# A change to a kernel

A Trainium2 kernel in raw Bass. Each change is traced through the code before it is run; then its result is given, and at the end why.

## The inputs

From the reference program:

~~~python
D_MODEL = 2048
BATCH = 1
SEQ = 512
DEPTH = 2
DEC_BATCH = 8
DEC_SEQ = 4
PAST_LEN = 1024
PAGE_SIZE = 128
N_A_LAYERS = DEPTH // 2
N_B_LAYERS = DEPTH - N_A_LAYERS
D_RNN = (D_MODEL * 5) // 4
LRU_BLOCK = 256
N_LRU_BLOCKS = D_RNN // LRU_BLOCK
CONV_W = 4
LRU_C = 8.0
HEAD_DIM = 128
N_HEADS = D_MODEL // HEAD_DIM
KV_HEADS = 4
GROUP = N_HEADS // KV_HEADS
ATT_WIDTH = N_HEADS * HEAD_DIM
KV_WIDTH = KV_HEADS * HEAD_DIM
Q_BLOCK = 128
LOGIT_BIAS_INIT = -8.0
EPS = 1e-6
kernel_name = "yoco_rglru_stickbreaking_step"
~~~

The reference program's inputs, by name, type and shape:

~~~text
x_prompt: float32 [1, 512, 2048]
x_sample: float32 [8, 4, 2048]
cache_k: float32 [80, 128, 4, 128]
cache_v: float32 [80, 128, 4, 128]
state_conv: float32 [8, 1, 3, 2560]
state_h: float32 [8, 1, 2560]
page_table: int32 [8, 8]
g_pre: float32 [2, 2048]
g_post: float32 [2, 2048]
a_w_in: float32 [1, 2048, 5120]
a_conv_w: float32 [1, 4, 2560]
a_conv_b: float32 [1, 2560]
a_w_r: float32 [1, 10, 256, 256]
a_b_r: float32 [1, 2560]
a_w_i: float32 [1, 10, 256, 256]
a_b_i: float32 [1, 2560]
a_lambda: float32 [1, 2560]
a_w_out: float32 [1, 2560, 2048]
kv_norm: float32 [2048]
w_k: float32 [2048, 512]
w_v: float32 [2048, 512]
b_w_in: float32 [1, 2048, 4096]
b_logit: float32 [1, 16]
b_w_out: float32 [1, 2048, 2048]
~~~

## The kernel

This version passes the check below. Parts that the changes do not touch are left out, as marked.

~~~python
from contextlib import ExitStack
import concourse.bass as bass
# ... lines 3 to 8 stand in the diff
P = 128
D = 2048
KD = D // P
SEQ = 512
NB, NT = 8, 4
NS = NB * NT
TOK = SEQ + NS
HALF = TOK // 2
RNN = 2560
KR = RNN // P
BLK = 256
NBLK = RNN // BLK
CW = 4
SW = CW - 1
LRU_C = 8.0
DH = 128
NH, NKV, GRP = 16, 4, 4
KVW = NKV * DH
PAGE = 128
NPAGE = 8
EPS = 1e-6
SCALE = DH ** -0.5
UT = 8
ROW_CW, ROW_CB, ROW_BR, ROW_BI, ROW_LAM, ROW_SC, ROW_SH = 0, 4, 5, 6, 7, 8, 8 + NB * SW
CROWS = ROW_SH + NB
# ... lines 34 to 39 stand in the diff
B_TILES = (8, 8, 4)
B_FIRST = ((0, 0), (0, 1), (1, 0), (1, 1), (0, 2), (1, 2))
B0 = A_UNITS
D0 = B0 + 3 * KD
E0 = D0 + 2 * (2 * NKV + 2 * NH)
E_FULL, E_SPLIT = KD - 6, 6
EH0 = E0 + 2 * E_FULL
H_UNITS = 4 * E_SPLIT
UNITS = EH0 + H_UNITS
SB0 = 4 * NBLK
SD0 = SB0 + KD
SE0 = SD0 + 2 * NKV + 2 * NH
SH0 = SE0 + E_FULL
RESIDUAL_AT = [2 * E_SPLIT + 2 + o * 9 // KD for o in range(KD)]
STEPS_A = 2 + 2 + 2 + 2 * 4 + 2 * 3
HEAD_STRIPS = 3 + GRP
STRIPS = [strip for k in range(NKV)
          for strip in [("k", k, 0), ("v", k, 0), ("q", k, 0), ("gate", k, 0)] + [("q", k, g) for g in range(1, GRP)]]
STRIPS += [("gate", k, g) for k in range(NKV) for g in range(1, GRP)]
# ... lines 59 to 63 left out
for a_ in range(4 * NH):
    STEPS_AT.setdefault(FIRST_STEP + 2 * HEAD_STRIPS * (a_ // 16) + STEP_UNITS[a_ % 16], []).append((a_ // 16, a_ // 4 % GRP, a_ % 4))
TURN_AT = {4: 0, **{FIRST_STEP - 1 + 2 * HEAD_STRIPS * k: k for k in range(1, NKV)}}
# ... lines 67 to 71 left out
        self.eng, self.sem, self.origin, self.local = eng, sem, 0, 0
    def done(self, ins):
        ins.then_inc(self.sem, 1)
        self.local += 1
        self.eng.wait_ge(self.sem, self.origin + self.local)
    def loop(self, i, first, per):
        self.start, self.per = self.origin + self.local, per
        self.origin, self.local = (i - first) * per + self.start, 0
    def leave(self, rounds):
        assert self.local == self.per, self.local
        self.origin, self.local = self.start + rounds * self.per, 0
def build(nc, a, out):
    ctx = ExitStack()
    with ctx:
        def sem(name):
            return ctx.enter_context(nc.semaphore(name))
# ... lines 88 to 94 stand in the diff
                offset = at[0]
                at[0] += (size + 31) // 32 * 32
            return nc.alloc_sbuf_tensor_at(name, list(shape), dt, offset=offset), offset
        U, U_AT = sb("U", [P, 40, TOK], F32R)
        Y, Y_AT = sb("Y", [P, KR, TOK])
        raw, _ = sb("raw", [P, 2, UT, P])
        WS, _ = sb("WS", [P, 2, 2, UT, P], F32R)
        GW, GW_AT = sb("GW", [P, 2, 2, BLK])
        GWS, GWS_AT = sb("GWS", [P, 2, 2, 2, BLK], F32R)
        T, T_AT = sb("T", [P, 12, 572])
        RS, _ = sb("RS", [P, TOK])
        CH, CH_AT = sb("CH", [P, KR, CROWS])
        C8, _ = sb("C8", [P, 2, KR])
        SM, _ = sb("SM", [P, 8, KR])
        GN, _ = sb("GN", [P, KD, 5])
        SO, SO_AT = sb("SO", [P, KR, SCOLS])
# ... lines 111 to 117 stand in the diff
        VST, _ = sb("VST", [P, KVW])
        PT, _ = sb("PT", [1, NB * NPAGE], I32)
        KVP = [sb("KVP0", [P, 4, SEQ], F32R, offset=GWS_AT)[0], sb("KVP1", [P, 4, SEQ], F32R, offset=Y_AT + KD * TOK * 4)[0]]
        KPG = [sb("KPG0", [P, 4, KVW], offset=GWS_AT)[0], sb("KPG1", [P, 4, KVW], offset=U_AT + 2 * KD * TOK * 4)[0]]
        VPG, _ = sb("VPG", [P, 4, KVW], offset=U_AT + 2 * KD * TOK * 4 + 4 * KVW * 4)
        KPT, _ = sb("KPT", [P, 4, KVW], offset=Y_AT + KD * TOK * 4)
        WPT, _ = sb("WPT", [P, 2, SEQ], offset=GW_AT)
        RUN, _ = sb("RUN", [P, SEQ], offset=CH_AT)
        NEW, _ = sb("NEW", [P, KR * SCOLS], offset=SO_AT)
        YO, _ = sb("YO", [P, 3, D], offset=U_AT)
        YO0, _ = sb("YO0", [P, 2, D], offset=U_AT + 2 * KD * TOK * 4)
        RAW2, _ = sb("RAW2", [P, 2, UT, P], offset=GWS_AT)
        WS2, _ = sb("WS2", [P, 2, UT, P], F32R, offset=Y_AT + KD * TOK * 4)
        WS3, _ = sb("WS3", [P, 2, UT, P], F32R, offset=T_AT + 8 * 572 * 4)
        WSX, _ = sb("WSX", [P, 2, 2, UT, P], F32R, offset=U_AT + 32 * TOK * 4)
        SSQ, _ = sb("SSQ", [P, 4, 5])
        RT, _ = sb("RT", [P, 5, 5])
        xin, _ = sb("xin", [P, 5, D], offset=Y_AT)
        prow, _ = sb("prow", [CROWS, RNN], offset=GW_AT)
        grow, _ = sb("grow", [5, D], offset=U_AT + 20 * TOK * 4)
        srow, _ = sb("srow", [SCOLS, RNN], offset=GW_AT)
        PS = ctx.enter_context(nc.psum_tensor("PS", [P, 2, 2, 512], F32))
        Z = ctx.enter_context(nc.psum_tensor("Z", [P, 2, 2, 512], F32))
# ... lines 141 to 149 left out
        x1_kept = sem("x1_kept")
        w_fold = sem("w_fold")
        k_high = sem("k_high")
        k_low = sem("k_low")
        v_high = sem("v_high")
        v_low = sem("v_low")
        kv_t = sem("kv_t")
        kv_t_out = sem("kv_t_out")
        k_stored = sem("k_stored")
        v_stored = sem("v_stored")
        q_high = sem("q_high")
        q_low = sem("q_low")
        sgb_ready = sem("sgb_ready")
        silu_done = sem("silu_done")
        qk_done = sem("qk_done")
        z_abs = sem("z_abs")
# ... lines 166 to 178 stand in the diff
        o_out = sem("o_out")
        y2_high = sem("y2_high")
        y2_low = sem("y2_low")
        y_sum = sem("y_sum")
        yt_done = sem("yt_done")
        yt_out = sem("yt_out")
        first_stored = sem("first_stored")
        half_in = [sem("half_in0"), sem("half_in1")]
        keys_in = [sem("keys_in0"), sem("keys_in1")]
        values_in = sem("values_in")
        last_values_in = sem("last_values_in")
        kp_t = sem("kp_t")
        kp_even = sem("kp_even")
        kp_odd = sem("kp_odd")
        kp_used = sem("kp_used")
        d_mask = sem("d_mask")
# ... lines 195 to 225 left out
        ident = sem("ident")
# ... lines 227 to 280 left out
        def query(k, b):
            return QS[:, k * P + b * GRP * NT:k * P + b * GRP * NT + QW]
# ... lines 283 to 300 left out
        def y_slot(kt, part):
            if kt < 2:
                return 36 + 2 * kt + part
            return kt - 2 + KD * part if kt < 2 + KD else 32 + 2 * (kt - 2 - KD) + part
        FIRST_Q = (2 * P, 2 * P, P, 0)
# ... lines 306 to 312 left out
        def _(sp):
# ... lines 314 to 374 left out
            def load_d(n):
# ... lines 376 to 379 left out
                else:
                    col = (k * GRP + g) * DH + (D if kind == "gate" else 0)
# ... lines 382 to 481 left out
            sp.wait_ge(stored, 64 + 128)
            sp.wait_ge(first_stored, 32)
            sp.wait_ge(k_stored, NKV * 32)
            sp.wait_ge(v_stored, NKV * 32)
        @block.gpsimd
        def _(pool):
            steps = Steps(pool, pool_step)
            steps.done(pool.memset(IDN[:], 0.0))
            pool.affine_select(out=IDN[:], in_=IDN[:], compare_op=ALU.not_equal, fill=1.0, base=0,
                               pattern=[[-1, P]], channel_multiplier=1).then_inc(ident, 1)
            pool.memset(ONE[:], 1.0).then_inc(ones, 1)
            tri = T[:, 10, 0:2 * P].rearrange("p (a n) -> p a n", a=2)
            steps.done(pool.memset(tri, 1.0))
            pool.affine_select(out=tri[:, 0], in_=tri[:, 0], compare_op=ALU.is_gt, fill=0.0, base=0,
                               pattern=[[-1, P]], channel_multiplier=1)
# ... lines 497 to 505 stand in the diff
                pool.wait_ge(unit_in[slot], of * 8 + 16 * (m // 2 + 1))
                g = GN[:, slot * UT:(slot + 1) * UT, gain:gain + 1].to_broadcast([P, UT, P])
                pool.tensor_tensor(raw[:, slot], raw[:, slot], g, ALU.mult).then_inc(w_fold, 1)
            def add_square(n, par, norm_no, first):
                pool.wait_ge(x_sq, n + 1)
                sq = T[:, 4 + par, 0:TOK]
                if first:
                    if norm_no:
                        pool.wait_ge(ms_done, norm_no)
                    ins = pool.tensor_copy(T[:, 6, 0:TOK], sq)
                else:
                    pool.wait_ge(sq_sum, n)
                    ins = pool.tensor_tensor(T[:, 6, 0:TOK], T[:, 6, 0:TOK], sq, ALU.add)
                ins.then_inc(sq_sum, 1)
            for f in range(KD):
# ... lines 521 to 538 left out
            for n in range(2, D_UNITS):
                fold(0, D0 + n, n % 2, G_KV if STRIPS[n // 2][0] in "kv" else G_PRE1)
                if n % (2 * HEAD_STRIPS) == 10 and n < 2 * HEAD_STRIPS * NKV:
# ... lines 542 to 545 left out
                if n == 2 * HEAD_STRIPS * NKV:
                    pool.wait_ge(stored, 64)
                    steps.done(pool.memset(ROWS, 1.0))
                    pool.affine_select(out=ROWS.rearrange("p (x t) -> p x t", t=NT), in_=ROWS.rearrange("p (x t) -> p x t", t=NT),
                                       compare_op=ALU.is_gt, fill=0.0, base=1, pattern=[[0, P // NT], [1, NT]],
# ... lines 551 to 565 left out
            for hs in range(2 * E_SPLIT):
# ... lines 567 to 570 left out
                pool.tensor_tensor(T[:, 6, cols], T[:, 6, cols], T[:, 4 + hs % 2, cols], ALU.add).then_inc(sq_sum, 1)
# ... lines 572 to 575 left out
        def _(pe):
            def three_pass(psum, w_hi, w_lo, x_hi, x_lo, first, last):
                pe.matmul(psum, w_hi, x_hi, start=first, stop=False)
                pe.matmul(psum, w_hi, x_lo, start=False, stop=False)
                return pe.matmul(psum, w_lo, x_hi, start=False, stop=last)
            def unit(m, slot, s, tiles, hi_of, lo_of, first, last, wait_tile=None, at_tile=None):
                pe.wait_ge(w_low, m + 1)
                for c, kt in enumerate(tiles):
                    if at_tile is not None:
                        at_tile(c)
                    if wait_tile is not None:
                        wait_tile(kt)
                    for h in range(2):
                        cols = slice(h * HALF, (h + 1) * HALF)
                        ins = three_pass(PS[:, s % 2, h, 0:HALF], WS[:, slot, 0, c, :], WS[:, slot, 1, c, :],
                                         U[:, hi_of(kt), cols], U[:, lo_of(kt), cols],
                                         first and c == 0, last and c == len(tiles) - 1)
                ins.then_inc(unit_done, 1)
                if at_tile is not None:
# ... lines 595 to 599 left out
            pe.wait_ge(ident, 1)
            pe.wait_ge(gains_in, 16 * 3)
            for t in range(KD):
                ins = pe.transpose(PS[:, 1, 0, t * 5:(t + 1) * 5], grow[:, t * P:(t + 1) * P], IDN[0:5, 0:5])
            ins.then_inc(rows_t, 1)
            def turn_x(f):
# ... lines 606 to 609 left out
                for t in range(4):
                    pe.transpose(Z[:, f % 2, 0, t * P:(t + 1) * P], xin[:, t, f * P:(f + 1) * P], IDN[:])
                if f == 0:
                    pe.wait_ge(x_in_s, 16)
                pe.transpose(Z[:, f % 2, 1, 0:NS], xin[0:NS, 4, f * P:(f + 1) * P], IDN[0:NS, 0:NS]).then_inc(x_t, 1)
                if f in ROW_TILES:
                    pe.wait_ge(rows_in, 16 * 7)
                    for t in range(10):
                        n = ROW_TILES.index(f) * 10 + t
                        ins = pe.transpose(Z[:, f % 2, 1, NS + t * CROWS:NS + (t + 1) * CROWS], prow[:, n * P:(n + 1) * P],
                                           IDN[0:CROWS, 0:CROWS])
                    ins.then_inc(rows_t, 1)
            def first_tile(kt, strips=(0, 1)):
# ... lines 623 to 629 left out
                for s in strips:
                    for h in range(2):
                        cols = slice(h * HALF, (h + 1) * HALF)
                        ins = three_pass(PS[:, s, h, 0:HALF], w[:, s, 0, kt % UT, :], w[:, s, 1, kt % UT, :],
                                         U[:, kt, cols], U[:, KD + kt, cols], kt == 0, kt == KD - 1)
# ... lines 635 to 653 left out
            def square_sum(o):
# ... lines 655 to 657 left out
                for h in range(2):
                    ins = pe.matmul(Z[:, 0, h, 0:HALF], ONE[:], T[:, 4 + o % 2, h * HALF:(h + 1) * HALF],
                                    start=o == 0, stop=o == KD - 1, skip_group_check=True)
# ... lines 661 to 664 left out
            def block_a(i, first):
# ... lines 666 to 673 left out
                for o in range(2):
                    for g in range(2):
# ... lines 676 to 678 left out
                        for k in range(2):
                            for h in range(2):
                                cols = slice(h * HALF, (h + 1) * HALF)
                                ins = three_pass(Z[:, g, h, 0:HALF], GWS[:, 0, g, k, o * P:(o + 1) * P],
                                                 GWS[:, 1, g, k, o * P:(o + 1) * P],
                                                 U[:, 32 + 2 * k, cols], U[:, 33 + 2 * k, cols], k == 0, k == 1)
# ... lines 685 to 706 left out
            for n in range(5):
                if n >= 2:
                    pe.wait_ge(st_out, n - 1)
                for t in range(4):
                    ins = pe.transpose(Z[0:SCOLS, 1, n % 2, t * P:(t + 1) * P], SO[:, 4 * n + t, :], IDN[:])
                ins.then_inc(st_t, 1)
            pe.wait_ge(sq_sum, KD)
            norm_sums(1, T[:, 6, 0:TOK])
            zs, later_sum, o_sum = Z[:, 0], Z[:, 1, 0], Z[:, 1, 1]
            def qk(k, g, s):
                n = k * 16 + 4 * g + s
                q0, j = FIRST_Q[s], 3 - s
                if s == 0:
                    pe.wait_ge(q_low, k * GRP + (g + 1))
                    if g == 0:
                        pe.wait_ge(k_low, k + 1)
# ... lines 723 to 730 stand in the diff
                pe.wait_ge(sp_low, n + 1)
                if n:
                    pe.wait_ge(arg_ready, n)
                pe.matmul(later_sum[:, q0:SEQ], TRI[:, 0, :], U[:, 36, q0:SEQ], start=s == 0, stop=False, skip_group_check=True)
                pe.matmul(later_sum[:, q0:SEQ], TRI[:, 0, :], U[:, 37, q0:SEQ], start=False, stop=s == 3,
                          skip_group_check=True).then_inc(later_done, 1)
            def rest(k, g, s):
                q0 = FIRST_Q[s]
                pe.wait_ge(arg_ready, k * 16 + 4 * g + s + 1)
                pe.matmul(later_sum[:, q0:SEQ], TRI[:, 1, :], U[:, 36, q0:SEQ], start=False, stop=False, skip_group_check=True)
                pe.matmul(later_sum[:, q0:SEQ], TRI[:, 1, :], U[:, 37, q0:SEQ], start=False, stop=False,
                          skip_group_check=True).then_inc(rest_done, 1)
            def pv(k, g, s):
                q0, j = FIRST_Q[s], 3 - s
                pe.wait_ge(at_low, k * 16 + 4 * g + s + 1)
                if s == 0:
                    if g == 0:
                        pe.wait_ge(v_low, k + 1)
                    if k or g:
                        pe.wait_ge(o_out, k * GRP + g)
                o = o_sum[:, q0:SEQ]
                hi, lo = KVP[k % 2][:, 2, j * P:(j + 1) * P], KVP[k % 2][:, 3, j * P:(j + 1) * P]
                pe.matmul(o, hi, U[:, 38, q0:SEQ], start=s == 0, stop=False, skip_group_check=True)
                pe.matmul(o, hi, U[:, 39, q0:SEQ], start=False, stop=False, skip_group_check=True)
                pe.matmul(o, lo, U[:, 38, q0:SEQ], start=False, stop=s == 3, skip_group_check=True).then_inc(pv_done, 1)
            def turn_kv(k, which):
# ... lines 757 to 764 left out
                for j in range(4):
                    pe.transpose(zs[:, 0, j * P:(j + 1) * P], T[:, 6 + which, j * P:(j + 1) * P], IDN[:])
                pe.transpose(zs[0:NS, 1, 0:P], T[:, 6 + which, SEQ:TOK], IDN[:]).then_inc(kv_t, 1)
# ... lines 768 to 772 left out
            def step_after(k, g, s):
# ... lines 774 to 777 left out
                elif k:
                    pv(k - 1, GRP - 1, 3)
                later(k, g, s)
            def attention(n, c):
# ... lines 782 to 794 left out
                if n == TAIL and c == 3:
                    pv(NKV - 1, GRP - 1, 3)
            def key_turn(j, i):
# ... lines 798 to 802 left out
                for k in range(NKV):
                    ins = pe.transpose(KT[:, k * P:(k + 1) * P], KPG[j % 2][:, i, k * DH:(k + 1) * DH], IDN[:])
                ins.then_inc(kp_t, 1)
            def scores(j, i):
# ... lines 807 to 810 left out
                for k in range(NKV):
# ... lines 812 to 814 left out
            def weights_turn(j):
                pe.wait_ge(d_exp, j + 2)
                pe.wait_ge(d_wt_out, event(j))
                for i in range(4):
                    ins = pe.transpose(WT[:, i * P:(i + 1) * P], DW[j % 2][:, i * P:(i + 1) * P], IDN[:])
                ins.then_inc(d_wt, 1)
            def new_weights_turn(h):
# ... lines 822 to 826 left out
                for i in range(4):
                    b = 4 * h + i
                    ins = pe.transpose(WT[0:NS, i * P:(i + 1) * P], WNEW[:, b * NS:(b + 1) * NS], IDN[:])
                ins.then_inc(d_wt, 1)
            def weigh(e, i, v, first, last):
                for k in range(NKV):
                    ins = pe.matmul(OS[k * QW:(k + 1) * QW, i * P:(i + 1) * P], WPT[:, e % 2, i * P + k * QW:i * P + (k + 1) * QW],
                                    v[:, k * DH:(k + 1) * DH], start=first and i == 0, stop=last and i == 3, skip_group_check=True)
# ... lines 835 to 854 left out
            def new_scores():
                pe.wait_ge(strip_out, SD0 + HEAD_STRIPS * NKV)
                pe.wait_ge(z_out, NH * 4)
                pe.wait_ge(d_rows, 1)
                pe.transpose(SC[:, NS:NS + 1 + NT], ROWS, IDN[0:1 + NT, 0:1 + NT]).then_inc(d_rows_t, 1)
                for b in range(NB):
                    for k in range(NKV):
# ... lines 862 to 904 left out
            def sums_turn(h):
# ... lines 906 to 910 left out
                for i in range(4):
                    ins = pe.transpose((KT, SC)[h][:, i * P:(i + 1) * P], OE[h][:, i * P:(i + 1) * P], IDN[:])
                ins.then_inc(d_turned, 1)
            def first_half(u, h, at_tile=None):
# ... lines 915 to 921 left out
                for c in range(UT):
                    kt = u * UT + c
                    if at_tile is not None:
                        at_tile(c)
                    pe.wait_ge(y2_low, kt + 1)
                    ins = three_pass(PS[:, 0, h, 0:HALF], WS[:, u, 0, c, :], WS[:, u, 1, c, :], U[:, x_hi(kt), cols],
                                     U[:, x_lo(kt), cols], kt == 0, kt == KD - 1)
# ... lines 929 to 945 left out
            def half_unit(v):
# ... lines 947 to 952 left out
                for c in range(UT):
                    kt = u * UT + c
                    ins = three_pass(PS[:, o % 2, h, 0:HALF], parts[:, 0, c, :], parts[:, 1, c, :],
                                     U[:, x_hi(kt), half(h)], U[:, x_lo(kt), half(h)], kt == 0, kt == KD - 1)
# ... lines 957 to 966 left out
            def turn_out(h, o):
# ... lines 968 to 971 left out
                for t in range(2):
                    c = (2 * h + t) * P
                    ins = pe.transpose(Z[:, 1, o % 2, t * P:(t + 1) * P], Y[:, o, c:c + P], IDN[:])
                if h == 1:
                    ins = pe.transpose(Z[0:NS, 0, o % 2, 0:P], Y[:, o, SEQ:TOK], IDN[:])
# ... lines 977 to 994 left out
        def _(act):
            def high(m, slot, n, tiles=UT, done=None, folded=False):
                act.wait_ge(unit_done, m - 1 if done is None else done)
# ... lines 998 to 1021 left out
            def x_split(f):
                act.wait_ge(x_out, f + 1)
                nc.scalar.activation(U[:, f, :], T[:, f % 4, 0:TOK], ACT.Copy,
# ... lines 1025 to 1068 left out
            def y_split(kt):
# ... lines 1070 to 1074 left out
                nc.scalar.activation(U[:, y_slot(kt, 0), :], Y[:, kt, :], ACT.Copy).then_inc(y_high, 1)
            def block_a(i, first, last=False):
                for s in range(8):
# ... lines 1078 to 1090 left out
                    if s in (3, 5):
                        j = (s - 3) // 2
                        act.wait_ge(xc_ready, i * 2 + (j + 1))
                        nc.scalar.activation(U[:, 32 + 2 * j, :], T[:, 2 + j, 0:TOK], ACT.Copy).then_inc(xc_high, 1)
# ... lines 1095 to 1139 left out
                square(i * 2 + 1, 1, y_one(Y[:, bass.ds(i * 2 + 1, 1), :]))
            pair_b(0, True, False)
            with act.Fori(1, KD // 2 - 1) as i:
                pair_b(i, False, False)
            pair_b(KD // 2 - 1, False, True)
            root(1)
            high(D0 + 1, 1, (D0 + 1) // 2, folded=True)
            for o in range(KD):
                act.wait_ge(x1_sum, o + 1)
                nc.scalar.activation(U[:, o, :], Y[:, o, :], ACT.Copy).then_inc(x1_high, 1)
                square(KD + o, o % 2, Y[:, o, :])
                if o == UT + 2:
                    high(D0 + 2, 0, 0, folded=True)
            root(2)
            def exp_logits(k, g, s):
                n = k * 16 + 4 * g + s
# ... lines 1156 to 1162 stand in the diff
                act.wait_ge(z_abs, n + 1)
                steps.done(nc.scalar.activation(T[:, 1, q], T[:, 1, q], ACT.Exp, scale=-1.0))
                nc.scalar.activation(T[:, 1, q], T[:, 1, q], ACT.Ln, bias=1.0).then_inc(l_ready, 1)
            def exp_arg(k, g, s):
                n = k * 16 + 4 * g + s
                q = slice(FIRST_Q[s], SEQ)
                act.wait_ge(arg_ready, n + 1)
                if n:
                    act.wait_ge(at_low, n)
                nc.scalar.activation(T[:, 4, q], T[:, 3, q], ACT.Exp).then_inc(at_exp, 1)
# ... lines 1173 to 1179 stand in the diff
            def sp_split(k, g, s):
                n = k * 16 + 4 * g + s
                q = slice(FIRST_Q[s], SEQ)
                act.wait_ge(sp_ready, n + 1)
                if s:
                    act.wait_ge(rest_done, k * 12 + 3 * g + s)
                elif n:
                    act.wait_ge(later_done, n)
                nc.scalar.activation(U[:, 36, q], T[:, 2, q], ACT.Copy).then_inc(sp_high, 1)
            def turned(k, which):
                act.wait_ge(kv_t, k * 2 + (which + 1))
                if k:
                    act.wait_ge(v_stored if which else k_stored, k * 32)
                nc.scalar.activation(T[:, 9 + which, 0:SEQ], Z[:, 0, 0, :], ACT.Copy)
                small = VST[0:NS, k * DH:(k + 1) * DH] if which else T[0:NS, 11, 0:DH]
                nc.scalar.activation(small, Z[0:NS, 0, 1, 0:P], ACT.Copy).then_inc(kv_t_out, 1)
            def v_split(k):
# ... lines 1197 to 1199 left out
                nc.scalar.activation(KVP[k % 2][:, 2, :], T[:, 10, 0:SEQ], ACT.Copy).then_inc(v_high, 1)
            def k_split(k):
# ... lines 1202 to 1204 left out
                if k >= 2:
                    act.wait_ge(qk_done, 16 * (k - 1))
                nc.scalar.activation(KVP[k % 2][:, 0, :], T[:, 6, 0:SEQ], ACT.Copy).then_inc(k_high, 1)
            def q_split(i, k, g):
                act.wait_ge(strip_out, SD0 + i + 1)
                if k or g >= 2:
                    act.wait_ge(qk_done, k * 16 + 4 * (g - 1))
                nc.scalar.activation(U[:, 32 + 2 * (g % 2), 0:SEQ], T[:, 5, 0:SEQ], ACT.Copy).then_inc(q_high, 1)
            def gate_sigmoid(i, k, g):
# ... lines 1214 to 1217 left out
                src = T[:, 6, 0:TOK] if g else Y[:, k * GRP, :]
# ... lines 1219 to 1221 left out
            def step(k, g, s):
                before = (k, g, s - 1) if s else (k, g - 1, 3) if g else (k - 1, GRP - 1, 3) if k else None
                if before:
                    exp_arg(*before)
                if s == 0:
                    exp_logits(k, g, 0)
                if before:
                    at_split(*before)
# ... lines 1230 to 1244 left out
            def keep_logs(j):
# ... lines 1246 to 1248 left out
                else:
                    act.wait_ge(v_stored if j else k_stored, NKV * 32)
# ... lines 1251 to 1267 left out
            def y2_split(o):
                act.wait_ge(unit_done, E0 - 1 if o < UT else E0)
                act.wait_ge(silu_done, GATES.index((o // GRP, o % GRP)) + 1)
                nc.scalar.activation(U[:, o, 0:SEQ], Y[:, o, 0:SEQ], ACT.Copy).then_inc(y2_high, 1)
            act.wait_ge(bias_in, 16)
            for n in range(D_UNITS):
# ... lines 1274 to 1302 left out
                if n == TAIL:
                    exp_arg(NKV - 1, GRP - 1, 3)
                    at_split(NKV - 1, GRP - 1, 3)
# ... lines 1306 to 1330 left out
            gate_sigmoid(D_UNITS // 2 - 1, NKV - 1, GRP - 1)
# ... lines 1332 to 1337 left out
            nc.scalar.activation(U[:, 0:KD, SEQ:TOK], Y[:, 0:KD, SEQ:TOK], ACT.Copy).then_inc(y2_new_high, 1)
# ... lines 1339 to 1394 left out
        def _(dve):
            steps = Steps(dve, dve_step)
            V = nc.vector
            def low(m, slot, tiles=UT):
                dve.wait_ge(w_high, m + 1)
                V.tensor_tensor(WS[:, slot, 1, 0:tiles, :], raw[:, slot, 0:tiles, :],
                                WS[:, slot, 0, 0:tiles, :].bitcast(F32), ALU.subtract).then_inc(w_low, 1)
# ... lines 1402 to 1404 left out
            def first_rest(m):
                dve.wait_ge(w_high, m + 1)
                ws = (WS, WSX)[m // 2 % 2] if m < 4 else WS
                V.tensor_tensor(ws[:, m % 2, 1], raw[:, m % 2], ws[:, m % 2, 0].bitcast(F32), ALU.subtract).then_inc(w_low, 1)
# ... lines 1409 to 1421 left out
            def x_rest(f):
                dve.wait_ge(x_high, f + 1)
                V.scalar_tensor_tensor(U[:, KD + f, :], T[:, f % 4, 0:TOK], GN[:, f, G_PRE0:G_PRE0 + 1],
                                       U[:, f, :].bitcast(F32), ALU.mult, ALU.subtract).then_inc(x_low, 1)
            ms, y, r, t = (RT[:, n, :] for n in range(4))
            for f in range(KD):
# ... lines 1428 to 1432 left out
                if f == KD - 2:
                    dve.wait_ge(ssq_done, 20)
                    steps.done(V.tensor_tensor(SSQ[:, 0:2, :], SSQ[:, 0:2, :], SSQ[:, 2:4, :], ALU.add))
                    steps.done(V.tensor_tensor(ms, SSQ[:, 0, :], SSQ[:, 1, :], ALU.add))
                    V.tensor_scalar(ms, ms, 1.0 / D, EPS, ALU.mult, ALU.add).then_inc(ms_out, 1)
# ... lines 1438 to 1441 left out
            steps.done(V.tensor_scalar(t, t, -0.5, 1.5, ALU.mult, ALU.add))
            steps.done(V.tensor_tensor(r, r, t, ALU.mult))
            for n in range(4):
                V.tensor_scalar(T[:, 6, n * P:(n + 1) * P], IDN[:], r[:, n:n + 1], None, ALU.mult)
            V.tensor_scalar(T[0:NS, 7, 0:NS], IDN[0:NS, 0:NS], r[0:NS, 4:5], None, ALU.mult).then_inc(diag_ready, 1)
# ... lines 1447 to 1452 left out
            def norm(k, between=None):
                ms, y, t = T[:, 7, 0:TOK], T[:, 8, 0:TOK], T[:, 9, 0:TOK]
                dve.wait_ge(ms_done, k + 1)
                V.tensor_scalar(halves(ms), Z[:, 0, :, 0:HALF], 1.0 / D, EPS, ALU.mult, ALU.add).then_inc(ms_out, 1)
                dve.wait_ge(ms_root, k + 1)
                steps.done(V.reciprocal(RS[:], y))
                if between is not None:
# ... lines 1460 to 1462 left out
                steps.done(V.tensor_scalar(t, t, -0.5, 1.5, ALU.mult, ALU.add))
# ... lines 1464 to 1468 left out
            def branch(i, j):
# ... lines 1470 to 1483 left out
                V.tensor_scalar(xc[:, 0:SEQ], xp[:, 0:SEQ], param(i, j, 0), param(i, j, ROW_CB), ALU.mult, ALU.add)
                steps.done(V.tensor_scalar(xcs, smp[:, :, 0:NT], param(i, j, 0), param(i, j, ROW_CB), ALU.mult, ALU.add))
                for k in range(1, CW):
                    V.scalar_tensor_tensor(xc[:, 0:SEQ], xp[:, k:k + SEQ], param(i, j, k), xc[:, 0:SEQ], ALU.mult, ALU.add)
                    ins = V.scalar_tensor_tensor(xcs, smp[:, :, k:k + NT], param(i, j, k), xcs, ALU.mult, ALU.add)
# ... lines 1489 to 1505 left out
            def one_minus_a2(i):
                dve.wait_ge(decay, i * 4 + 4)
                for j in range(2):
# ... lines 1509 to 1511 left out
                    V.scalar_tensor_tensor(q, q, 1.0, T[:, 8 + j, 0:TOK], ALU.add, ALU.mult).then_inc(q_ready, 1)
            def recur(i, j):
# ... lines 1514 to 1521 left out
                steps.done(V.tensor_tensor(b0, b0, SM[:, 5, 0:NB], ALU.add))
                steps.done(V.tensor_tensor_scan(h, av, b, 0.0, ALU.mult, ALU.add))
# ... lines 1524 to 1527 left out
            def decay_rates():
                dve.wait_ge(lam_abs, 1)
                e, s_, s2, q = (SM[:, n, :] for n in (1, 2, 3, 4))
                steps.done(V.tensor_scalar(s_, e, 2.0, None, ALU.add))
# ... lines 1532 to 1535 left out
                for n in (17, 15, 13, 11, 9, 7, 5, 3):
                    steps.done(V.scalar_tensor_tensor(q, q, 1.0 / n, s2, ALU.add, ALU.mult))
                steps.done(V.scalar_tensor_tensor(q, q, 1.0, s_, ALU.add, ALU.mult))
                steps.done(V.tensor_scalar(s2, CH[:, :, ROW_LAM], -1.0, 0.0, ALU.mult, ALU.max))
                steps.done(V.scalar_tensor_tensor(s_, q, 2.0, s2, ALU.mult, ALU.add))
                steps.done(V.tensor_scalar(C8[:, 0, :], s_, -LRU_C, None, ALU.mult))
                steps.done(V.tensor_scalar(C8[:, 1, :], s_, LRU_C, None, ALU.mult))
            def y_rest(kt):
                dve.wait_ge(y_high, kt + 1)
                V.tensor_tensor(U[:, y_slot(kt, 1), :], Y[:, kt, :], U[:, y_slot(kt, 0), :].bitcast(F32),
                                ALU.subtract).then_inc(y_low, 1)
            def block_a(i, first, last=False):
                for s in range(8):
# ... lines 1549 to 1559 left out
                    if s == 1:
                        dve.wait_ge(gw_high, i + 1)
                        V.tensor_tensor(GWS[:, 1], GW[:], GWS[:, 0].bitcast(F32), ALU.subtract).then_inc(gw_low, 1)
# ... lines 1563 to 1568 left out
                    if s == 5:
                        for j in range(2):
                            dve.wait_ge(xc_high, i * 2 + (j + 1))
                            V.tensor_tensor(U[:, 33 + 2 * j, :], T[:, 2 + j, 0:TOK], U[:, 32 + 2 * j, :].bitcast(F32),
                                            ALU.subtract).then_inc(xc_low, 1)
# ... lines 1574 to 1623 left out
            norm(1)
            low(D0 + 1, 1)
            def residual(o, gain, done):
                steps.done(V.scalar_tensor_tensor(Y[:, o, :], Y[:, o, :], GN[:, o, gain:gain + 1], RS[:], ALU.mult, ALU.mult))
                turn = o // 4 + (1 if done is x1_sum else 5)
                dve.wait_ge(x_back[o % 4], 16 * turn)
                V.tensor_tensor(Y[:, o, :], Y[:, o, :], T[:, o % 4, 0:TOK], ALU.add).then_inc(done, 1)
            def x1_rest(o):
                dve.wait_ge(x1_high, o + 1)
                V.tensor_tensor(U[:, KD + o, :], Y[:, o, :], U[:, o, :].bitcast(F32), ALU.subtract).then_inc(x1_low, 1)
            for o in range(KD):
                residual(o, G_POST0, x1_sum)
                if o:
                    x1_rest(o - 1)
                if o == UT + 4:
                    low(D0 + 2, 0)
# ... lines 1640 to 1657 stand in the diff
                V.tensor_tensor(U[:, 37, q], T[:, 2, q], U[:, 36, q].bitcast(F32), ALU.subtract).then_inc(sp_low, 1)
# ... lines 1659 to 1669 stand in the diff
                V.tensor_tensor(U[:, 39, q], T[:, 4, q], U[:, 38, q].bitcast(F32), ALU.subtract).then_inc(at_low, 1)
            def head_out(k, g):
                dve.wait_ge(pv_done, k * 16 + 4 * g + 4)
                y = Y[:, k * GRP + g, 0:SEQ]
                if g:
                    V.tensor_copy(y, o_sum).then_inc(o_out, 1)
                else:
                    V.tensor_tensor(y, y, o_sum, ALU.mult).then_inc(o_out, 1)
            def strip(i):
                kind, k, g = STRIPS[i]
                ps = PS[:, i % 2]
                dve.wait_ge(unit_done, D0 + 2 * i + 2)
                if kind == "q":
                    V.tensor_tensor(T[:, 5, 0:HALF], ps[:, 0, 0:HALF], RS[:, 0:HALF], ALU.mult)
                    V.tensor_tensor(T[:, 5, HALF:SEQ], ps[:, 1, 0:SEQ - HALF], RS[:, HALF:SEQ], ALU.mult)
                    qs = QS[:, k * P:(k + 1) * P].rearrange("p (b g t) -> p b g t", b=NB, g=GRP)[:, :, g, :]
# ... lines 1686 to 1688 left out
                if kind == "gate":
                    if g:
                        dve.wait_ge(kv_t, 2 * NKV)
                        dve.wait_ge(silu_done, GATES.index((k, g)))
                    to = T[:, 6, 0:TOK] if g else Y[:, k * GRP, :]
# ... lines 1694 to 1701 left out
            def silu(k, g):
                n = GATES.index((k, g))
                dve.wait_ge(sgb_ready, n + 1)
                y = Y[:, k * GRP + g, :]
# ... lines 1706 to 1710 left out
                else:
                    V.tensor_tensor(y, y, T[:, 8, 0:TOK], ALU.mult).then_inc(silu_done, 1)
                    dve.wait_ge(silu_done, n + 1)
            def q_rest(k, g):
                dve.wait_ge(q_high, k * GRP + g + 1)
                V.tensor_tensor(U[:, 33 + 2 * (g % 2), 0:SEQ], T[:, 5, 0:SEQ],
                                U[:, 32 + 2 * (g % 2), 0:SEQ].bitcast(F32), ALU.subtract).then_inc(q_low, 1)
            def k_rest(k):
                dve.wait_ge(k_high, k + 1)
                V.tensor_tensor(KVP[k % 2][:, 1, :], T[:, 6, 0:SEQ], KVP[k % 2][:, 0, :].bitcast(F32), ALU.subtract).then_inc(k_low, 1)
            def v_rest(k):
                dve.wait_ge(v_high, k + 1)
                V.tensor_tensor(KVP[k % 2][:, 3, :], T[:, 10, 0:SEQ], KVP[k % 2][:, 2, :].bitcast(F32), ALU.subtract).then_inc(v_low, 1)
            def step(k, g, s, next_unit):
                before = (k, g, s - 1) if s else (k, g - 1, 3) if g else (k - 1, GRP - 1, 3) if k else None
                if before:
# ... lines 1727 to 1734 stand in the diff
                if before:
                    at_rest(*before)
                sp_rest(k, g, s)
            def key_copy(c):
                dve.wait_ge(kp_t, c + 1)
                if c >= 4:
                    dve.wait_ge(kp_used, c - 3)
                V.tensor_copy(KPT[:, c % 4, :], KT).then_inc(kp_odd, 1)
            def new_rows():
                dve.wait_ge(d_mask, 1)
                for n in range(2):
                    ins = V.tensor_copy(ROWS[0:1].rearrange("p (k n g t) -> p n k g t", k=NKV, n=2, g=GRP)[:, n],
                                        BIAS[0:1, :].rearrange("p (k g) -> p k g", g=GRP).unsqueeze(3).to_broadcast([1, NKV, GRP, NT]))
                ins.then_inc(d_rows, 1)
            def new_logits():
# ... lines 1750 to 1753 left out
                V.tensor_scalar(new_z, SC[:, 0:NS], SCALE, LBIAS, ALU.mult, ALU.add).then_inc(d_zout, 1)
            def new_tokens():
# ... lines 1756 to 1759 left out
                steps.done(V.scalar_tensor_tensor(new_sp, new_z, 0.0, new_l, ALU.max, ALU.add))
                V.memset(later_[:, :, NT - 1], 0.0)
                steps.done(V.tensor_tensor(new_rest, new_z, new_sp, ALU.subtract))
                steps.done(V.tensor_tensor(sp_, sp_, earlier, ALU.mult))
                for t in range(NT - 2, -1, -1):
                    steps.done(V.tensor_tensor(later_[:, :, t], later_[:, :, t + 1], sp_[:, :, t + 1], ALU.add))
                V.tensor_tensor(new_sum, later_[:, :, 0], sp_[:, :, 0], ALU.add)
                V.tensor_tensor(new_arg, new_rest, new_later, ALU.subtract).then_inc(d_arg, 1)
# ... lines 1768 to 1772 left out
            def logits(j):
# ... lines 1774 to 1776 left out
                V.tensor_scalar(DZ[j % 2], SC, SCALE, LBIAS, ALU.mult, ALU.add).then_inc(d_zout, 1)
            def run_sums(j):
                dve.wait_ge(d_zout, j + 2)
                dve.wait_ge(d_l, j + 2)
                if j == 0:
                    dve.wait_ge(k_stored, NKV * 32)
                steps.done(V.scalar_tensor_tensor(DL[j % 2], DZ[j % 2], 0.0, DL[j % 2], ALU.max, ALU.add))
                last = by_sequence(DL[j % 2], 4)[:, :, PAGE - 1]
                carry = new_sum[:, j // 2:j // 2 + 4] if j % 8 == 0 else by_sequence(DI[(j - 1) % 2], 4)[:, :, 0]
                steps.done(V.tensor_tensor(last, last, carry, ALU.add))
                V.tensor_tensor_scan(DI[j % 2][:, ::-1], RUN[:, ::-1], DL[j % 2][:, ::-1], 0.0, ALU.mult, ALU.add).then_inc(d_scan, 1)
                dve.wait_ge(d_scan, j + 1)
                V.tensor_tensor(DZ[j % 2], DZ[j % 2], DI[j % 2], ALU.subtract).then_inc(d_arg, 1)
            def y2_rest(o):
                dve.wait_ge(y2_high, o + 1)
                V.tensor_tensor(U[:, KD + o, 0:SEQ], Y[:, o, 0:SEQ], U[:, o, 0:SEQ].bitcast(F32), ALU.subtract).then_inc(y2_low, 1)
            dve.wait_ge(bias_in, 16)
            dve.wait_ge(masks, 1)
            for n in range(D_UNITS):
                j = n - PAGES_AT
                if n == 4:
                    dve.wait_ge(x1_kept, 16 * KD)
                kind, k, g = STRIPS[n // 2 - 1] if n >= 2 and n % 2 == 0 else (None, 0, 0)
                if kind:
                    strip(n // 2 - 1)
                next_unit = n + 1 if 3 <= n < D_UNITS - 1 else None
                for t, step_ in enumerate(STEPS_AT.get(n, ())):
                    step(*step_, next_unit if t == 0 else None)
                if kind == "q":
                    q_rest(k, g)
                if kind == "k":
                    k_rest(k)
                if n - 1 in TURN_AT:
# ... lines 1810 to 1816 stand in the diff
                if n == TAIL + 1:
                    head_out(NKV - 1, GRP - 1)
                if j == 0:
                    new_logits()
                if 0 <= j < NHALF:
                    key_copy(4 * j + 1)
                if j == 0:
                    new_tokens()
                    new_weights()
                if 1 <= j <= NHALF:
                    run_sums(j - 1)
                if n == D_UNITS - 1:
                    low(E0, 0)
                elif next_unit is not None and n not in STEPS_AT:
                    low(D0 + next_unit, next_unit % 2)
                if n % 2 and n >= 3 and STRIPS[n // 2 - 1][0] == "gate":
# ... lines 1833 to 1843 left out
            silu(NKV - 1, GRP - 1)
            for o in range(UT, KD):
                y2_rest(o)
            for h in range(2):
                dve.wait_ge(silu_done, NH)
                dve.wait_ge(d_turned, h + 1)
                for k in range(NKV):
                    n0 = SEQ + 4 * h * NT
                    y = Y[:, k * GRP:(k + 1) * GRP, n0:n0 + 4 * NT].rearrange("p g (b t) -> p g b t", t=NT)
                    o = (KT, SC)[h].rearrange("p (b k r) -> p k b r", b=4, k=NKV)[:, k, :, 0:GRP * NT]
# ... lines 1854 to 1857 left out
            V.tensor_tensor(U[:, KD:2 * KD, SEQ:TOK], Y[:, 0:KD, SEQ:TOK], U[:, 0:KD, SEQ:TOK].bitcast(F32),
                            ALU.subtract).then_inc(y2_new, 1)
# ... lines 1860 to 1873 left out
            def half_norm(h):
                hms, hy, hr, ht = (RT[:, n, 0:3] for n in range(4))
                dve.wait_ge(ms_done, 4 + 2 * h)
                V.tensor_scalar(hms, Z[:, 0, 0, 0:3], 1.0 / D, EPS, ALU.mult, ALU.add).then_inc(ms_out, 1)
# ... lines 1878 to 1881 left out
                steps.done(V.tensor_scalar(ht, ht, -0.5, 1.5, ALU.mult, ALU.add))
                steps.done(V.tensor_tensor(hr, hr, ht, ALU.mult))
                for n in range(2):
                    V.tensor_scalar(T[:, 7, n * P:(n + 1) * P], IDN[:], hr[:, n:n + 1], None, ALU.mult)
                V.tensor_scalar(T[:, 7, 2 * P:HALF], IDN[:, P - HALF % P:P], hr[:, 2:3], None, ALU.mult).then_inc(diag_ready, 1)
# ... lines 1887 to 1889 left out
            def half_residual(h, o):
# ... lines 1891 to 1893 left out
                V.tensor_tensor(y, y, T[:, o % 4, half(h)], ALU.add).then_inc(y_sum, 1)
            def half_low(v):
                dve.wait_ge(w_high, EH0 + v + 1)
                parts = half_parts(v)
                V.tensor_tensor(parts[:, 1], half_raw(v), parts[:, 0].bitcast(F32), ALU.subtract).then_inc(w_low, 1)
# ... lines 1899 to 1919 left out
_OUTS = [(1, SEQ, D), (NB, NT, D), (1, 1, SW, RNN), (1, 1, RNN), (1, SEQ, NKV, DH), (1, SEQ, NKV, DH),
         (NB, 1, SW, RNN), (NB, 1, RNN), (NB, NT, NKV, DH), (NB, NT, NKV, DH)]
# ... lines 1922 to 1937 left out
~~~

## The check

Each version is built for the chip and then run in the instruction-level simulator with its race detector on. The run must end, and the outputs must be finite and agree with the reference within bounds. A version can fail by a data race, a semaphore race, a deadlock, NaN or inf, wrong values, a read of memory that it has not written, or a refusal by the build. The simulator fills memory that was never written with NaN and refuses most reads of bytes that still belong to an earlier tile. The race detector takes semaphore waits and drains, with what follows from them, as order. Queue order serves between TensorE's matmuls and transposes, except in the row-tile case below; on another engine it does not order a compute instruction's write after an earlier compute instruction's read, whatever the distance. It also counts as data races, when nothing orders them, two engines on one PSUM bank and 32-partition quadrant, reads included; two matmuls from different row tiles of one tiling mode into one bank and quadrant; and two Pool instructions in which different Q7 cores both read or both write the same 16 partitions, the cores being counted from each operand's start partition. A wait on an engine's compute instruction covers its earlier compute instructions. Most reads of SBUF or PSUM bytes last written under another tensor's name are refused, padding included.

## Change 1, to the kernel above

~~~diff
--- before.py
+++ after.py
@@ -3,6 +3,7 @@
 from concourse import mybir
 F32 = mybir.dt.float32
 F32R = mybir.dt.float32r
+BF16 = mybir.dt.bfloat16
 I32 = mybir.dt.int32
 ALU = mybir.AluOpType
 ACT = mybir.ActivationFunctionType
@@ -34,6 +35,7 @@
 ST_CP, ST_HP, ST_CS, ST_HS = 0, SW, SW + 1, SW + 1 + NB * SW
 SCOLS = ST_HS + NB
 G_PRE0, G_PRE1, G_POST0, G_POST1, G_KV = range(5)
+HIDDEN = -2.0 ** 90
 XPW = SW + SEQ + NB * (SW + NT)
 XPS = SW + SEQ
 A_UNITS = 8 * NBLK
@@ -88,7 +90,7 @@
         base = (nc.sbuf_base + 31) // 32 * 32 if isinstance(nc.sbuf_base, int) else 0
         at = [base]
         def sb(name, shape, dt=F32, offset=None):
-            size = 4
+            size = 2 if dt is BF16 else 4
             for n in shape[1:]:
                 size *= n
             if offset is None:
@@ -111,7 +113,8 @@
         IDN, _ = sb("IDN", [P, P])
         ONE, _ = sb("ONE", [P, P])
         TRI, _ = sb("TRI", [P, 2, P], F32R)
-        MSK, _ = sb("MSK", [P, 2 * P])
+        HIDE, _ = sb("HIDE", [P, 2 * P], BF16)
+        IDR, _ = sb("IDR", [P, P], BF16)
         BIAS, _ = sb("BIAS", [P, NH])
         QS, _ = sb("QS", [P, NH * NS + GRP * NT])
         KST, _ = sb("KST", [P, NKV, NS])
@@ -166,13 +169,13 @@
         z_out = sem("z_out")
         l_ready = sem("l_ready")
         sp_ready = sem("sp_ready")
+        logs_ready = sem("logs_ready")
         sp_high = sem("sp_high")
         sp_low = sem("sp_low")
         later_done = sem("later_done")
         arg_ready = sem("arg_ready")
         rest_done = sem("rest_done")
         at_exp = sem("at_exp")
-        at_masked = sem("at_masked")
         at_high = sem("at_high")
         at_low = sem("at_low")
         pv_done = sem("pv_done")
@@ -497,9 +500,13 @@
             steps.done(pool.affine_select(out=tri[:, 1], in_=tri[:, 1], compare_op=ALU.is_ge, fill=0.0, base=0,
                                           pattern=[[1, P]], channel_multiplier=-1))
             steps.done(pool.tensor_copy(TRI[:], tri))
-            steps.done(pool.memset(MSK[:], 1.0))
-            steps.done(pool.affine_select(out=MSK[:], in_=MSK[:], compare_op=ALU.is_gt, fill=0.0, base=-P,
+            hide = T[:, 11, 0:2 * P]
+            steps.done(pool.memset(hide, 0.0))
+            steps.done(pool.affine_select(out=hide, in_=hide, compare_op=ALU.is_gt, fill=HIDDEN, base=-P,
                                           pattern=[[1, 2 * P]], channel_multiplier=-1))
+            steps.done(pool.tensor_copy(HIDE[:], hide))
+            pool.wait_ge(ident, 1)
+            steps.done(pool.tensor_copy(IDR[:], IDN[:]))
             pool.memset(QS[:, NH * NS:], 0.0)
             pool.memset(VST[:], 0.0).then_inc(masks, 1)
             def fold(of, m, slot, gain):
@@ -723,8 +730,14 @@
                         pe.wait_ge(kv_t_out, k * 2 + 2)
                 if n >= 2:
                     pe.wait_ge(z_out, n - 1)
-                three_pass(zs[:, s % 2, q0:SEQ], KVP[k % 2][:, 0, j * P:(j + 1) * P], KVP[k % 2][:, 1, j * P:(j + 1) * P],
-                           U[:, 32 + 2 * (g % 2), q0:SEQ], U[:, 33 + 2 * (g % 2), q0:SEQ], True, True).then_inc(qk_done, 1)
+                hi, lo = KVP[k % 2][:, 0, j * P:(j + 1) * P], KVP[k % 2][:, 1, j * P:(j + 1) * P]
+                q_hi, q_lo = U[:, 32 + 2 * (g % 2), q0:SEQ], U[:, 33 + 2 * (g % 2), q0:SEQ]
+                z = zs[:, s % 2, q0:SEQ]
+                n_hide = 2 * P if s == 0 else P
+                pe.matmul(z, hi, q_hi, start=True, stop=False, skip_group_check=True)
+                pe.matmul(z, hi, q_lo, start=False, stop=False, skip_group_check=True)
+                pe.matmul(z[:, 0:n_hide], IDR[:], HIDE[:, 2 * P - n_hide:], start=False, stop=False, skip_group_check=True)
+                pe.matmul(z, lo, q_hi, start=False, stop=True, skip_group_check=True).then_inc(qk_done, 1)
             def later(k, g, s):
                 n = k * 16 + 4 * g + s
                 q0 = FIRST_Q[s]
@@ -1156,7 +1169,7 @@
                 q = slice(FIRST_Q[s], SEQ)
                 act.wait_ge(qk_done, n + 1)
                 if n:
-                    act.wait_ge(sp_ready, n)
+                    act.wait_ge(logs_ready, n)
                 bias = BIAS[:, k * GRP + g:k * GRP + g + 1]
                 nc.scalar.activation(T[:, 1, q], Z[:, 0, s % 2, q], ACT.Abs, scale=SCALE, bias=bias).then_inc(z_abs, 1)
                 nc.scalar.activation(T[:, 0, q], Z[:, 0, s % 2, q], ACT.Identity, scale=SCALE, bias=bias).then_inc(z_out, 1)
@@ -1173,7 +1186,7 @@
             def at_split(k, g, s):
                 n = k * 16 + 4 * g + s
                 q = slice(FIRST_Q[s], SEQ)
-                act.wait_ge(at_masked, n + 1)
+                act.wait_ge(at_exp, n + 1)
                 if n:
                     act.wait_ge(pv_done, n)
                 nc.scalar.activation(U[:, 38, q], T[:, 4, q], ACT.Copy).then_inc(at_high, 1)
@@ -1640,18 +1653,15 @@
             x1_rest(KD - 1)
             norm(2, lambda: low(D0 + 3, 1))
             later_sum, o_sum = Z[:, 1, 0], Z[:, 1, 1]
-            def masked_part(tile, s):
-                q0 = FIRST_Q[s]
-                return (tile[:, q0:q0 + 2 * P], MSK[:, :]) if s == 0 else (tile[:, q0:q0 + P], MSK[:, P:2 * P])
             def softplus(k, g, s):
                 n = k * 16 + 4 * g + s
                 q = slice(FIRST_Q[s], SEQ)
                 dve.wait_ge(l_ready, n + 1)
                 dve.wait_ge(z_out, n + 1)
-                V.scalar_tensor_tensor(T[:, 3, q], T[:, 0, q], 0.0, T[:, 1, q], ALU.min, ALU.subtract)
-                steps.done(V.scalar_tensor_tensor(T[:, 2, q], T[:, 0, q], 0.0, T[:, 1, q], ALU.max, ALU.add))
-                part, mask = masked_part(T[:, 2], s)
-                V.tensor_tensor(part, part, mask, ALU.mult).then_inc(sp_ready, 1)
+                V.scalar_tensor_tensor(T[:, 2, q], T[:, 0, q], 0.0, T[:, 1, q], ALU.max, ALU.add).then_inc(sp_ready, 1)
+                if n:
+                    dve.wait_ge(at_exp, n)
+                V.scalar_tensor_tensor(T[:, 3, q], T[:, 0, q], 0.0, T[:, 1, q], ALU.min, ALU.subtract).then_inc(logs_ready, 1)
             def sp_rest(k, g, s):
                 q = slice(FIRST_Q[s], SEQ)
                 dve.wait_ge(sp_high, k * 16 + 4 * g + s + 1)
@@ -1659,11 +1669,8 @@
             def exponent(k, g, s):
                 q = slice(FIRST_Q[s], SEQ)
                 dve.wait_ge(later_done, k * 16 + 4 * g + s + 1)
+                dve.wait_ge(logs_ready, k * 16 + 4 * g + s + 1)
                 V.tensor_tensor(T[:, 3, q], T[:, 3, q], later_sum[:, q], ALU.subtract).then_inc(arg_ready, 1)
-            def mask_weights(k, g, s):
-                dve.wait_ge(at_exp, k * 16 + 4 * g + s + 1)
-                part, mask = masked_part(T[:, 4], s)
-                V.tensor_tensor(part, part, mask, ALU.mult).then_inc(at_masked, 1)
             def at_rest(k, g, s):
                 q = slice(FIRST_Q[s], SEQ)
                 dve.wait_ge(at_high, k * 16 + 4 * g + s + 1)
@@ -1727,8 +1734,6 @@
                     exponent(*before)
                 if next_unit is not None:
                     low(D0 + next_unit, next_unit % 2)
-                if before:
-                    mask_weights(*before)
                 if s == 1 and (k or g):
                     head_out(*((k, g - 1) if g else (k - 1, GRP - 1)))
                 softplus(k, g, s)
@@ -1810,7 +1815,6 @@
                     v_rest(TURN_AT[n - 1])
                 if n == TAIL:
                     exponent(NKV - 1, GRP - 1, 3)
-                    mask_weights(NKV - 1, GRP - 1, 3)
                     at_rest(NKV - 1, GRP - 1, 3)
                 if n == TAIL - 1:
                     new_rows()
~~~

### Trace

1. Hunks in order.
- New `BF16` and `HIDDEN = -2.0 ** 90`; `sb` counts 2 bytes per BF16 element.
- `MSK` goes; `HIDE` [P,256] BF16 and `IDR` [P,128] BF16 come.
- Semaphore `logs_ready` is added, `at_masked` removed.
- Pool builds `hide` in `T[:, 11, 0:2*P]`, copies it to `HIDE`, and copies `IDN` to `IDR`.
- PE `qk` becomes four matmuls into `zs[:, s % 2, q0:SEQ]`, one of them IDR by HIDE.
- ACT `exp_logits` waits `logs_ready`; `at_split` waits `at_exp`.
- DVE `softplus` swaps its two writes, loses the mask product, and gains an `at_exp` wait; `exponent` gains a wait; `mask_weights` and its two calls go.

2. Space. MSK took 1024 B per partition; HIDE and IDR take 512 + 256. The total shrinks, offsets stay multiples of 32, and one semaphore replaces one.

3. Does HIDE hold the old mask? The select keeps where n - 128 - p > 0 and fills otherwise, with the same base, pattern and multiplier as MSK. Kept cells are 0, filled ones -2^90, a power of two and so exact in bf16.
For s = 0: q0 = 256, j = 3, n_hide = 256, slice `HIDE[:, 0:]`. Query 256+n and key 384+p are kept for n - 128 - p > 0: strictly earlier keys.
For s = 1: q0 = 256, j = 2, slice `HIDE[:, 128:]`, kept for n > p. For s = 2: q0 = 128, j = 1. For s = 3: q0 = 0, j = 0. All are the diagonal block. Indices agree.

4. Is the added matmul right? It gives lhsT.T @ rhs, which for an identity is HIDE[m, n]; off-diagonal products are zeros times a finite number, so no NaN. Both operands are bf16 in SBUF, the output is fp32 PSUM, at most 256 columns in one bank.
Accumulation: `pe.matmul(z, hi, q_hi, start=True...)` clears the bank's bits and writes all columns of z. By the Trainium skill's PSUM page, later matmuls without the first flag add where the bit is set, and columns 0:n_hide are set. The `lo` pass then adds to the whole of z. Three products remain, hi·hi, hi·lo and lo·hi, so unmasked logits gain only 0. The other live bank, zs[:, (s+1)%2], is untouched by the clear.

5. Do hidden cells stay finite? z is about -1.24e27 · 0.0884 = -1.1e26 plus a small bias. Abs is 1.1e26; `ACT.Exp, scale=-1.0` gives 0; `ACT.Ln, bias=1.0` gives ln 1 = 0. `T[:, 2]` = max(z,0) + 0 = 0, which the removed product gave. `T[:, 3]` = -1.1e26; minus `later_sum` it stays finite, and Exp gives 0, the removed masked weight. The U parts of 0 are 0 and 0. Values match.

6. Are HIDE and IDR written before PE reads them? Pool: memset, `affine_select`, copy, each under `steps.done`; `pool.wait_ge(ident, 1)` covers IDN's last write before the IDR copy, itself under `steps.done`. Then `pool.memset(VST[:], 0.0).then_inc(masks, 1)`. PE has no printed `masks` wait in `qk`. DVE has `dve.wait_ge(masks, 1)` before the D loop, and `q_rest`, `k_rest` follow it; `qk` waits `q_low` and `k_low` from those at s = 0. Each later s follows on the PE queue. The chain orders the reads. Every Pool operand starts at partition 0, so cores keep their own partitions.

7. Does `T[:, 11]` as scratch collide? `tri` uses `T[:, 10]` the same way a moment earlier, and both finish under `steps.done` before any later Pool instruction. Printed early writers use T rows 0–9: `x_split` reads `T[:, f % 4]`, squares 4 and 5, norm 6–9. The first use of row 11 in block A, if any, and the Pool instructions in lines 521 to 538 it would hang on, are left out; no printed line shows an unordered access. WS3 overlaps rows 8–11, but its units are in the last phase, judging by its `parts` use there. This remains the one place not fully visible.

8. DVE `softplus` at n, write of `T[:, 2]`. Prior readers: `sp_split(n-1)` on ACT and `sp_rest(n-1)` on DVE. `exponent(n-1)`, earlier in the same step, waits `later_done` ≥ n; PE `later(n-1)` waited `sp_low` ≥ n, and `sp_rest` had waited `sp_high` ≥ n. Both reads are done. At n = 0 the last rows' reads by `residual` (o = 14, 15) are behind `x1_high` 16, which needs `x1_sum` 16, waited by `x1_rest(15)`.

9. Write of `T[:, 3]`. Prior reader: ACT `exp_arg(n-1)`, which increments `at_exp` to n; `dve.wait_ge(at_exp, n)` closes it. That reader waited `arg_ready` n, so DVE's own earlier access is covered too. `exponent(n)` waits `logs_ready` n+1 before touching row 3: read after write on one engine, closed.

10. `exp_logits(n)` overwrites rows 0 and 1. Both are read by the two DVE instructions of `softplus(n-1)`; `logs_ready` n comes on the second, and a wait on it covers the first. The earlier wait on `sp_ready` would no longer have sufficed, and it was changed. `sp_split` still waits `sp_ready` n+1, which now sits on the sole writer of row 2.

11. Removed `mask_weights` and its waits. Row 4 is written by `exp_arg(n)` after `at_low` ≥ n, covering `at_rest(n-1)`; `at_split(n-1)` read it before `at_high`, which `at_rest` waited. `at_split(n)` now waits `at_exp` n+1, its real producer, on its own engine. `at_rest` waits `at_high`, so the row is complete. At TAIL, n = 63: `exponent` then `at_rest`, against ACT `exp_arg`, `at_split`; nothing waits the deleted semaphore in printed lines.

12. Deadlock? Trip n = 0: no `at_exp` wait. Trip 1: DVE `exponent(0)` needs `later_done` 1, from PE `later(0)`, which needs `sp_low` 1 from `sp_rest(0)`. Then `softplus(1)` needs `at_exp` 1: ACT `exp_arg(0)` heads its step and needs only `arg_ready` 1, already issued. Trip 16 (s = 0): ACT runs `exp_arg(15)` before `exp_logits(16)`, which needs `logs_ready` 16, from `softplus(15)`, which needs `at_exp` 15, an earlier ACT instruction. Trip 63: `at_exp` 63 comes from `exp_arg(62)`, which needs `at_low` 62, in DVE step 62. `at_split(62)` needs `pv_done` 62, whose `pv(61)` hangs on `at_low` 62. The ACT step's tail is left out, but every dependency points to an earlier step or an earlier line of the same one. No cycle appears.

13. Semaphore counts. `logs_ready` rises once per step on DVE alone, as do `sp_ready` and `arg_ready`; `at_exp` rises on ACT alone. No mixed increments.

14. Weighing. No fault is found in values, order or legality. The riskiest new access is the second write of `T[:, 3]`, closed by `dve.wait_ge(at_exp, n)`; next is PE's read of HIDE, closed by `dve.wait_ge(masks, 1)` through `q_low`. The residue is the row 11 scratch against unseen block A lines. The forecast is a pass.

Verdict before the run: it passes the check (chance of passing: 84 in 100).

### Result

The version passed the check. It also gave the right result on a Trainium2 chip.

## Why change 1 passed

A near version failed with a data race:

~~~text
RaceCondition: Single-core race (core 0)
WRITE(T_55) without proper synchronization with prior op READ(T_55) which is Activation instruction #422, but this WRITE is only synchronized with Activation instructions through #420.
Prior Instruction I-12762 : ACT Activation wait:S[arg_ready]>=1 out=[dt.float32@T_55_set+2544:[[6864, 128], [1, 256]]] in=[dt.float32@T_55_set+1972:[[6864, 128], [1, 256]], 0, 1, 0] func=ActivationFunctionType.Exp  update:S[at_exp]++1
[cut]
~~~

From that version to this one:

~~~diff
--- before.py
+++ after.py
@@ -170,4 +170,5 @@
         l_ready = sem("l_ready")
         sp_ready = sem("sp_ready")
+        logs_ready = sem("logs_ready")
         sp_high = sem("sp_high")
         sp_low = sem("sp_low")
@@ -1169,5 +1170,5 @@
                 act.wait_ge(qk_done, n + 1)
                 if n:
-                    act.wait_ge(sp_ready, n)
+                    act.wait_ge(logs_ready, n)
                 bias = BIAS[:, k * GRP + g:k * GRP + g + 1]
                 nc.scalar.activation(T[:, 1, q], Z[:, 0, s % 2, q], ACT.Abs, scale=SCALE, bias=bias).then_inc(z_abs, 1)
@@ -1658,6 +1659,8 @@
                 dve.wait_ge(l_ready, n + 1)
                 dve.wait_ge(z_out, n + 1)
-                V.scalar_tensor_tensor(T[:, 3, q], T[:, 0, q], 0.0, T[:, 1, q], ALU.min, ALU.subtract)
                 V.scalar_tensor_tensor(T[:, 2, q], T[:, 0, q], 0.0, T[:, 1, q], ALU.max, ALU.add).then_inc(sp_ready, 1)
+                if n:
+                    dve.wait_ge(at_exp, n)
+                V.scalar_tensor_tensor(T[:, 3, q], T[:, 0, q], 0.0, T[:, 1, q], ALU.min, ALU.subtract).then_inc(logs_ready, 1)
             def sp_rest(k, g, s):
                 q = slice(FIRST_Q[s], SEQ)
@@ -1667,4 +1670,5 @@
                 q = slice(FIRST_Q[s], SEQ)
                 dve.wait_ge(later_done, k * 16 + 4 * g + s + 1)
+                dve.wait_ge(logs_ready, k * 16 + 4 * g + s + 1)
                 V.tensor_tensor(T[:, 3, q], T[:, 3, q], later_sum[:, q], ALU.subtract).then_inc(arg_ready, 1)
             def at_rest(k, g, s):
~~~

The easiest place to break was row 3 of `T`. Before the change, `mask_weights` ran ahead of `softplus` in a step and did `dve.wait_ge(at_exp, k * 16 + 4 * g + s + 1)` for the preceding step. That wait also ordered the DVE write of `T[:, 3, q]` after ACT's `Exp` read of the same row in `exp_arg`. The change deletes `mask_weights`, so the ordering had to be restated: `if n:` / `dve.wait_ge(at_exp, n)` before the `ALU.min` write.

The near version lacks that wait and writes row 3 first. Its message names the prior reader: an ACT `Exp` with `wait:S[arg_ready]>=1` and `update:S[at_exp]++1`, reading `T_55_set+1972`. Offset 1972 less 3 · 572 = 1716 leaves 256, the start of `q` for s = 0: row 3, step 0. The racing write is not named; it is likely `softplus` of step 1, which also starts at 256.

Because the row 3 write now comes second, `sp_ready` no longer covers it or its read of rows 0 and 1. `logs_ready` does, in `exp_logits` and `exponent`. The deciding rule, from the message and the stated check, is that a write needs a wait covering an earlier read on another engine. The chip run was right.

The trace in hindsight. Step 9 decided it: "`dve.wait_ge(at_exp, n)` closes it". Step 10 rightly saw that `sp_ready` would no longer suffice, and step 12 that the new wait makes no cycle.

The count in step 12 holds: trip 63 waits `at_exp` 63, raised by `exp_arg` of trip 62, which waits `at_low` 62.

Steps 7 and 12 rested on left-out lines: the early users of `T` row 11, and the tail of ACT's `step`. Step 6 placed `q_rest` and `k_rest` after `dve.wait_ge(masks, 1)`, which the printed loop shows. The pass settles both doubts for the simulator; the right result on the chip agrees with it.

To carry over. When a change deletes a block with a semaphore wait, list every later write on that engine which that wait also protected, and check that each is still ordered after the earlier reader, by a wait or drain or by what follows from them.
